# A change to a kernel

A Trainium2 kernel in raw Bass. Each change is traced through the code before it is run; then its result is given, and at the end why.

## The inputs

From the reference program:

~~~python
D_MODEL = 1024
BATCH = 1
SEQ = 256
DEPTH = 2
CHUNK = 64
N_MEM = 256
ROPE_THETA = 10000.0
LN_EPS = 1e-5
POOL_GROUPS = 4
POOL_GROUP_DIM = 128
POOL_WINDOWS = (2, 4, 8, 16)
POOL_WIDTH = POOL_GROUPS * POOL_GROUP_DIM
ATT_HEADS = 8
ATT_HEAD_DIM = 64
ATT_WIDTH = ATT_HEADS * ATT_HEAD_DIM
IDX_HEADS = 8
IDX_HEAD_DIM = 64
TOPK_MAX = 256
Q_BLOCK = 128
MEM_HEADS = 4
MEM_HEAD_DIM = 128
MEM_WIDTH = MEM_HEADS * MEM_HEAD_DIM
N_BRANCH = 3
BRANCH_WIDTH = 512
IN_WIDTHS = (POOL_WIDTH, ATT_WIDTH, ATT_WIDTH, ATT_WIDTH, IDX_HEADS * IDX_HEAD_DIM,
             IDX_HEAD_DIM, IDX_HEADS, MEM_WIDTH, N_BRANCH * D_MODEL)
D_IN = sum(IN_WIDTHS)
N_EXPERTS = 16
N_GROUPS = 4
EXPERTS_PER_GROUP = N_EXPERTS // N_GROUPS
TOP_K_EXPERTS = 2
GROUP_SCORE_TOPK = 2
D_EXPERT = 512
MOE_BLOCK = 128
DN_ALPHA = (2 * DEPTH) ** 0.25
DN_BETA = (8 * DEPTH) ** -0.25
HEAD_DIM = 64
MIX_WIDTH = D_MODEL
N_HEADS_TOTAL = MIX_WIDTH // HEAD_DIM
SWA_HEADS = N_HEADS_TOTAL // 2
WINDOW = 128
def setup_inputs(seed=0):
    out = dict(first_inputs(seed))
    for name, value in second_inputs(seed + 1).items():
        if name != "x":
            out[name + "_2"] = value
    return out
def setup_inputs(seed=0):
    import zlib
    import numpy as np
    out = dict(_drawn_inputs(seed))
    spreads = {}
    factors = {'b_in': 2.811,
     'pool_scale': 5.107,
     'norm1_2': 3.345,
     'swa_q_norm_2': 8.0,
     'swa_k_norm_2': 8.0,
     'swa_sinks_2': 8.0,
     'fox_q_norm_2': 8.0,
     'fox_k_norm_2': 8.0,
     'mlstm_i_bias_2': 64.0,
     'mlstm_out_norm_2': 7.484}
    for name, (base, spread) in spreads.items():
        noise = np.random.default_rng([zlib.crc32(name.encode()), seed]).standard_normal(out[name].shape)
        drawn = base * np.exp(spread * noise) if base else spread * noise
        out[name] = __import__('jax').numpy.asarray(drawn.astype(out[name].dtype))
    for name, factor in factors.items():
        out[name] = (out[name] * factor).astype(out[name].dtype)
    return out
~~~

## The kernel

This version passes the check below. Parts that the changes do not touch are left out, as marked.

~~~python
import numpy as np
from contextlib import ExitStack
import concourse.bass as bass
from concourse import mybir
F32 = mybir.dt.float32
F32R = mybir.dt.float32r
I32 = mybir.dt.int32
ALU = mybir.AluOpType
ACT = mybir.ActivationFunctionType
AX = mybir.AxisListType
P = 128
S = 256
TB = S // P
D = 1024
# ... lines 15 to 17 left out
N_MEM = 256
BANK = 512
POOL_GROUPS = 4
POOL_WINDOWS = (2, 4, 8, 16)
HD = 64
# ... lines 23 to 25 left out
MEM_HEADS = 4
# ... lines 27 to 30 left out
N_EXPERTS, N_GROUPS, PER_GROUP, D_EXPERT = 16, 4, 4, 512
SLOTS = 64
PAIRS = N_EXPERTS // 2
DN_ALPHA = (2 * DEPTH) ** 0.25
LN_EPS = 1e-5
SWA_HEADS, SWA_KV, FOX_HEADS, MLSTM_HEADS = 8, 2, 4, 4
# ... lines 37 to 90 left out
    def wait_ge(self, sem, value):
        if self.passed.get(sem.name, 0) < value:
            self.engine.wait_ge(sem, value)
            self.passed[sem.name] = value
class Signal:
    def __init__(self, sem, per_layer, before=0):
        self.sem, self.per_layer, self.before = sem, per_layer, before
    def at(self, l, i=0):
        return self.sem, self.before + l * self.per_layer + i + 1
    def last(self, l):
        return self.sem, self.before + (l + 1) * self.per_layer
class Steps:
    def __init__(self, lane, sem):
        self.lane, self.sem, self.count = lane, sem, 0
# ... lines 105 to 111 left out
        self.first, self.count, self.full = first, count, full
        self.freed, self.fills, self.turn, self.place = {}, [0] * count, -1, {}
    def take(self, key, freed_by, at=None):
# ... lines 115 to 121 left out
    def of(self, key):
        return self.place[key]
# ... lines 124 to 156 left out
        at = self.pieces[self.started].position
# ... lines 158 to 173 left out
    _, _, (r0, r1), (c0, c1) = piece
    return P, (r1 - r0) // P, c1 - c0
def weight_plan(first_layers, second_layers):
    plan = []
    for l in range(first_layers):
        for cut in Z_CUTS:
# ... lines 180 to 188 left out
        for a in (0, BANK):
            plan += [(w, True) for w in halves("w_out", (l,), (0, D), (a, a + BANK), "rows")]
        for pair in range(PAIRS + 1):
            if pair < PAIRS:
                for w in ("w1", "w3"):
                    both = [halves(w, (l, 2 * pair + j), (0, D), (0, D_EXPERT), "rows") for j in range(2)]
                    plan += [(both[j][half], False) for half in range(2) for j in range(2)]
            if pair:
                both = [halves("w2", (l, 2 * pair - 2 + j), (0, D_EXPERT), (0, D), "cols") for j in range(2)]
                plan += [(both[j][half], False) for half in range(2) for j in range(2)]
    for l in range(second_layers):
        for cut in Z2_CUTS:
            plan += [(w, True) for w in halves("w_in_2", (l,), (0, D), cut, "rows")]
        for a in (0, BANK):
            plan += [(w, False) for w in halves("w_out_2", (l,), (0, D), (a, a + BANK), "rows")]
        for j in range(0, D_FF + BANK, BANK):
            if j < D_FF:
                plan += [(w, True) for w in halves("w_ff1_2", (l,), (0, D), (j, j + BANK), "cols")]
            if j:
                plan += [(w, True) for w in halves("w_ff2_2", (l,), (j - BANK, j), (0, D), "cols")]
    return plan
def packed_places(plan):
    places, at = {}, 0
# ... lines 212 to 220 left out
def build_program(nc, t, out, first_layers=DEPTH, second_layers=DEPTH):
    with ExitStack() as ctx:
        def sb(name, *shape, dt=F32):
            return ctx.enter_context(nc.sbuf_tensor(name + "_sb", [P, *shape], dt))
# ... lines 225 to 227 left out
        def two_faced(name, *shape):
            width = int(np.prod(shape))
            tile = sb(name, *shape)
            rounded_face[tile.name] = nc.alloc_sbuf_tensor_at(name + "_rounded", [P, *shape], F32R,
                                                              offset=nc.sbuf_base - 4 * width)
            return tile
        def rounded(ap):
            return bass.AP(tensor=rounded_face[ap.tensor.name], offset=ap.offset, ap=ap.ap)
        def reread(ap):
            return rounded(ap).bitcast(F32)
        consts = sb("consts", CONST_WIDTH)
# ... lines 239 to 245 stand in the diff
        cut = [0]
        def part(*shape, rows=P):
            width = int(np.prod(shape))
            cut[0] += width
            assert cut[0] <= REGION
            return shaped(region[0:rows, cut[0] - width:cut[0]], *shape)
        def shaped(flat, *shape):
            return flat if len(shape) == 1 else flat.rearrange(
                "p (a b) -> p a b" if len(shape) == 2 else "p (a b c) -> p a b c", **dict(zip("abc", shape)))
# ... lines 255 to 258 left out
        bias_row = region[0:1, cut[0]:cut[0] + C_MQ]
        probs = part(8, S)
        mem_probs = part(MEM_HEADS, S)
# ... lines 262 to 264 left out
        mqT = part(MEM_HEADS, S)
# ... lines 266 to 268 left out
        mem_rows = shaped(region[:, TB * C_MQ + 4 * TB * 5 * HD:TB * C_MQ + 4 * TB * 5 * HD + TB * D], TB, D)
        memT = mergedT
        band = shaped(region[:, band_at:band_at + POOL_GROUPS * TB * S], POOL_GROUPS, TB, S)
        pool_w = shaped(region[:, band_at + POOL_GROUPS * TB * S:band_at + POOL_GROUPS * TB * S + BANK], POOL_GROUPS, P)
        norm_at = band_at + 8 * S
        norm_rows = shaped(region[:, norm_at:norm_at + 2 * D], 2, D)
        def z_probsT(h, n):
            return shaped(z[:, h // 4, C_Q + h % 4 * S:C_Q + (h % 4 + n) * S], n, S)
        cut[0] = 0
        sel = part(TB, N_EXPERTS, SLOTS)
        selT = [part(TB, P) for _ in range(2)]
        tokensT = [part(KC, 4 * SLOTS) for _ in range(2)]
        opened = [part(D_EXPERT) for _ in range(2)]
# ... lines 282 to 293 stand in the diff
        swa = dict(turned=part(TB, 10 * HD), probs=part(8, S), probsT=part(8, S), qT=part(4, S), kT=part(2, S))
        swa["scratch"] = shaped(swa["probsT"].rearrange("p h k -> p (h k)")[:, 0:TB * 10 * HD], TB, 10 * HD)
        fox = dict(turned=part(TB, 8 * HD), scratch=part(TB, 4 * HD), qT=part(2, S), kT=part(2, S),
                   probs=xT[0][:, 0:4, :], probsT=xT[0][:, 4:8, :])
        mls = dict(turned=part(TB, 4 * HD), scratch=part(TB, 8 * HD), qT=part(2, S), kT=part(2, S),
                   probs=xT[1][:, 0:4, :], probsT=xT[1][:, 4:8, :])
        squares = shaped(region[:, 0:TB * D], TB, D)
        hiddenT = [[shaped(region[:, (2 * i + k) * 4 * S + TB * D:(2 * i + k + 1) * 4 * S + TB * D], 4, S) for k in range(2)]
                   for i in range(2)]
        small = sb("small", SMALL)
        penalty = sb("penalty", TB, S)
        over = sb("over", 1, dt=I32)[0:1, :]
        bias_cols = sb("bias_cols", DEPTH, (D_IN - C_MQ) // P)
        pool_scale = sb("pool_scale", DEPTH, POOL_GROUPS)
        router_w = two_faced("router_w", KC, N_EXPERTS)
        router_parts = [two_faced("router_hi", KC, N_EXPERTS), router_w]
        router_b = sb("router_b", N_EXPERTS)
        rms_cols = sb("rms_cols", DEPTH, 2, KC)
        head_gain = sb("head_gain", DEPTH, 4, HD)
        mlstm_gain = sb("mlstm_gain", DEPTH, MLSTM_HEADS * HD)
        sinks = sb("sinks", DEPTH, SWA_HEADS)
        gate_bias = sb("gate_bias", DEPTH, 12)
        positions = sb("positions", TB, dt=I32)
        pos_cos = sb("pos_cos", TB, HALF)
        pos_sin = sb("pos_sin", TB, HALF)
        psum = ctx.enter_context(nc.psum_tensor("psum", [P, 8, BANK], F32))
        def const(name):
            at, width = CONST_AT[name]
            return consts[:, at:at + width]
        ident = const("ident")
        upto = const("upto").rearrange("p (b t) -> p b t", b=TB)
        reach_of = {n: const(n).rearrange("p (b t) -> p b t", b=TB) for n in ("dsa_reach", "swa_reach", "causal")}
        small_at, stats = [0], {}
        def row_of(r, rows):
            return ident[0:rows, r:r + 1].to_broadcast([rows, P])
        def stat(key, *shape):
            if key not in stats:
# ... lines 331 to 333 left out
                stats[key] = shaped(small[:, small_at[0] - width:small_at[0]], *shape)
# ... lines 335 to 338 left out
        dense, loose = Banks(0, 4, bank_full[0:4]), Banks(4, 4, bank_full[4:8])
        held = psum[:, 0:4, :].rearrange("p (b h) n -> p b (h n)", b=TB)
        weights_used, used_count = sem("weights_used"), [0]
        plan = weight_plan(first_layers, second_layers)
        places = packed_places([piece for piece, _ in plan])
# ... lines 344 to 348 left out
        def signal(name, per_layer):
            return Signal(sem(name), per_layer)
# ... lines 351 to 354 left out
        bias_in, mem_in, band_in, norm_in = (signal(n, 1) for n in ("bias_in", "mem_in", "band_in", "norm_in"))
        def landed(s, l, loads):
            return s.sem, 16 * loads * (l + 1)
        xT_hi, xT_lo, x_normed, x_added = (signal(n, c) for n, c in (("xT_hi", 8), ("xT_lo", 8), ("x_normed", 4), ("x_added", 8)))
        ln_aggregated, ln_rooted, ln_shifted, ln_centred = (
            signal(n, c) for n, c in (("ln_aggregated", 2), ("ln_rooted", 2), ("ln_shifted", 2), ("ln_centred", 4)))
        z_made = signal("z_made", 2 * len(Z_CUTS))
        angle_ranged, angle_made, router_hi_made, router_lo_made = (
            signal(n, c) for n, c in (("angle_ranged", 4), ("angle_made", 4), ("router_hi", 1), ("router_lo", 1)))
        iq_roped, iqT_made, ik_roped, ikT_made = (
            signal(n, c) for n, c in (("iq_roped", 2), ("iqT_made", 2), ("ik_roped", 2), ("ikT_made", 1)))
        memT_made, mk_made, mv_made, mq_made = (
            signal(n, c) for n, c in (("memT_made", 4), ("mk_made", 4), ("mv_made_sinks_exped", 2), ("mq_made", 4)))
        related, scored = signal("related", 16), signal("scored", 16)
        differ_made, pooled = signal("differ_made", 4), signal("pooled", 4)
        q_roped, qT_made = signal("q_roped", 4), signal("qT_made", 4)
        dsa_scored, dsa_lowered, dsa_exped, dsa_shared, dsa_turned, dsa_out = (
            signal(n, c) for n, c in (("scores_masked", 16), ("tops_lowered", 2), ("rows_exped", 16), ("rows_shared", 2),
                                      ("probs_turned", 6), ("values_out", 8)))
        mem_scored, mem_lowered, mem_exped, mem_shared, mem_turned, mem_out = (
            signal(n, c) for n, c in (("scores_copied", 8), ("side_tops_lowered", 2), ("side_rows_exped", 8), ("side_rows_shared", 2),
                                      ("side_probs_turned", 4), ("side_values_out", 8)))
        gate_opened, weighed, merged = signal("gate_opened", 24), signal("weighed", 24), signal("merged", 16)
# ... lines 378 to 383 stand in the diff
            signal(n, c) for n, c in (("spread", 8), ("rowsT_made", 8), ("gated", 16), ("slot_gated", 2), ("most_made", 1),
                                      ("top_made", 1), ("over_known", 1)))
        r_hi, r_lo, squared, rms_rooted, rms_shared = (
            signal(n, c) for n, c in (("r_hi", 16), ("r_lo", 16), ("squared", 4), ("rms_rooted", 2), ("rms_shared", 2)))
        z2_made = signal("z2_made", 2 * len(Z2_CUTS))
        swa_summed, swa_rooted, swa_roped, swa_qk_made = (
            signal(n, c) for n, c in (("swa_summed", 4), ("swa_rooted", 4), ("swa_roped", 2), ("swa_qk_made", 3)))
# ... lines 391 to 393 left out
        sink_lowered = signal("sink_lowered", 2)
        decay_low, decay_logged, logs_made, sums_made, keys_added, key_rows_made = (
            signal(n, 1) for n in ("decay_low", "decay_logged", "logs_made", "sums_made", "keys_added", "key_rows_made"))
        fox_summed, fox_rooted, fox_normed, fox_qk_made = (
            signal(n, c) for n, c in (("fox_summed", 4), ("fox_rooted", 4), ("fox_normed", 4), ("fox_qk_made", 2)))
# ... lines 399 to 401 left out
        mls_qk_made, mls_open, mls_gated, mls_lowered, mls_weighed, mls_floored, mls_scored, mls_turned = (
            signal(n, c) for n, c in (("mls_qk_made", 2), ("mls_open", 2), ("mls_gated", 8), ("mls_lowered", 2),
                                      ("mls_weighed", 8), ("mls_floored", 2), ("mls_scored", 8), ("mls_turned", 3)))
        mls_valued, mls_summed, mls_rooted, mls_opened, mls_y = (
            signal(n, c) for n, c in (("mls_valued", 2), ("mls_summed", 2), ("mls_rooted", 2), ("mls_opened", 2), ("mls_y", 1)))
        relued, relu_squared, hidden_hi, hidden_lo = (
            signal(n, 32) for n in ("relued", "relu_squared", "hidden_hi", "hidden_lo"))
        res_added, ff_added = signal("res_added", 4), signal("ff_added", 4)
        cos2 = const("rope_cos").rearrange("p (b d) -> p b d", b=TB)
        sin2 = const("rope_sin").rearrange("p (b d) -> p b d", b=TB)
        routed = sb("routed", 2, TB, N_EXPERTS)
        gates_w, slots = routed[:, 0, :, :], routed[:, 1, :, :]
        slot_gate = sb("slot_gate", PAIRS)
        decay_sums = sb("decay_sums", TB, 8)
        key_rows = upT[0][0:8, :]
        flat_sel = sel.rearrange("p b e s -> p b (e s)")
        def matmul(dst, lhsT, rhs, first, last):
            return nc.tensor.matmul(dst, lhsT, rhs, start=first, stop=last, skip_group_check=True)
        def product(dst, lhsT, rhs, first, last):
            if len(lhsT) == 2 and len(rhs) == 2:
                (p, dp), (q, dq) = ([rounded(o) for o in both] for both in (lhsT, rhs))
# ... lines 423 to 425 left out
            lhsT, rhs = ([reread(o) for o in both] if len(both) == 2 else both for both in (lhsT, rhs))
# ... lines 427 to 498 left out
        def pe_held(l, name, lhs, ready):
            for half in range(2):
                pieces = [ring.next() for _ in range(2)]
                for part_, piece in enumerate(pieces):
                    for b in range(TB):
                        key = (name, l, half, b)
                        if part_ == 0:
                            _, free, full = dense.take(key, x_added.at(l, half * 2 + b) if name == "mixed" else res_added.at(l, half * 2 + b),
# ... lines 507 to 572 left out
        def pe_mem_scores(l, b):
            for h in range(MEM_HEADS):
# ... lines 575 to 578 left out
                matmul(psum[:, i, 0:N_MEM], mqT[:, h, b * P:(b + 1) * P], mkT[:, h, :], True, True).then_inc(full, 1)
# ... lines 580 to 606 left out
        def tensor_mix(l):
# ... lines 608 to 663 left out
            pe_turn_probs(("mem_probs", l, 1), mem_probs, MEM_HEADS, TB, [mem_turned.at(l, 2 + n) for n in range(2)], mem_shared.at(l, 1))
# ... lines 665 to 679 left out
        def tensor_route(l):
            E = N_EXPERTS
            pe_turn_x(l, 1, [x_normed.at(l, b) for b in range(TB)])
# ... lines 683 to 686 left out
            for c in range(KC):
                last = product(psum[0:E, i, 0:S], [w[:, c, :] for w in router_parts], [o[:, c, :] for o in xT], c == 0, c == KC - 1)
# ... lines 689 to 692 left out
            for b in range(TB):
                last = nc.tensor.transpose(psum[:, i, b * E:(b + 1) * E], late_gatesT[:, b * P:(b + 1) * P], ident[0:E, 0:E])
# ... lines 695 to 698 left out
            mask = stat("mask", TB, E)
            for b in range(TB):
                for sb_ in range(b + 1):
                    last = matmul(psum[:, i, b * E:(b + 1) * E], upto[:, sb_, b * P:(b + 1) * P], mask[:, sb_, :], sb_ == 0, sb_ == b)
            last.then_inc(full, 1)
        def pe_dispatch(l, quarter):
            for c in range(0, KC, 2):
# ... lines 706 to 716 stand in the diff
            for name, freed_by in (("w1", sig_read.at(l, pair)), ("w3", rows_made.at(l, pair))):
                i, free, full = loose.take((name, l, pair), freed_by)
                for half in range(2):
                    pieces = [ring.next() for _ in range(2)]
                    pe.wait_ge(*free)
# ... lines 722 to 724 left out
                    for c in range(KC // 2):
                        for j in range(2):
                            at, k = (2 * (pair % 2) + j) * SLOTS, half * KC // 2 + c
                            last = matmul(psum[j * SLOTS:(j + 1) * SLOTS, i, :], src[:, k, at:at + SLOTS],
# ... lines 729 to 732 left out
                            ring.release(piece, loose.of((name, l, pair))[1])
                    else:
                        used(last, *pieces)
        def pe_experts_down(l, pair):
            rows, rowsT = hidden_rows[pair % 2], expertT[pair % 2]
            i, free, full = loose.take(("spread", l, pair), spread.at(l, pair))
            pe.wait_ge(*free)
            for b in range(TB):
                last = nc.tensor.transpose(psum[:, i, b * P:(b + 1) * P], flat_sel[:, b, pair * P:(pair + 1) * P], ident)
            last.then_inc(full, 1)
            i, free, full = loose.take(("rowsT", l, pair), rowsT_made.at(l, pair))
            pe.wait_ge(*rows_made.at(l, pair))
            pe.wait_ge(*free)
            for f in range(4):
                last = nc.tensor.transpose(psum[:, i, f * P:(f + 1) * P], rows[:, f * P:(f + 1) * P], ident)
            last.then_inc(full, 1)
            for half in range(2):
                pieces = [ring.next() for _ in range(2)]
                i, free, full = loose.take(("y", l, pair, half), gated.at(l, pair * 2 + half))
# ... lines 752 to 755 left out
                for f in range(4):
                    for j in range(2):
                        last = matmul(psum[j * SLOTS:(j + 1) * SLOTS, i, :], rowsT[:, f, j * SLOTS:(j + 1) * SLOTS],
                                      pieces[j].raw[:, f, :], f == 0, f == 3)
                last.then_inc(full, 1)
# ... lines 761 to 767 stand in the diff
                        _, free, full = dense.take(("experts", l, half, b), x_added.at(l, 4 + half * 2 + b), at=b * 2 + half)
# ... lines 769 to 776 stand in the diff
            E = N_EXPERTS
            pe_dispatch(l, 0)
            for pair in range(PAIRS + 1):
                if pair < PAIRS:
                    pe_experts_up(l, pair)
                if pair == 0:
                    i, free, full = loose.take(("slot_gate", l), slot_gated.last(l))
                    pe.wait_ge(*free)
                    for n in range(PAIRS):
                        for b in range(TB):
                            last = matmul(psum[:, i, n * E:(n + 1) * E], flat_sel[:, b, n * P:(n + 1) * P], gates_w[:, b, :],
                                          b == 0, b == TB - 1)
                    last.then_inc(full, 1)
                    i, free, full = loose.take(("most", l), top_made.at(l))
                    pe.wait_ge(*most_made.at(l))
                    pe.wait_ge(*free)
                    nc.tensor.transpose(psum[0:1, i, 0:P], stat("most", 1), ident).then_inc(full, 1)
                if pair:
                    pe_experts_down(l, pair - 1)
                    if pair % 2 == 1 and pair < PAIRS - 1:
                        pe_dispatch(l, (pair + 1) // 2)
                    pe_gather(l, pair - 1)
        def pe_turn_rms(l, k, ready):
            for n, c in enumerate(range(0, KC, 2)):
# ... lines 801 to 804 left out
                for j in range(2):
                    for b in range(TB):
                        last = nc.tensor.transpose(psum[:, i, j * S + b * P:j * S + (b + 1) * P], x[:, b, (c + j) * P:(c + j + 1) * P], ident)
# ... lines 808 to 857 left out
        def tensor_second(l):
# ... lines 859 to 916 left out
            for j in range(steps + 1):
# ... lines 918 to 930 left out
                if j:
                    hidden = hiddenT[(j - 1) % 2]
                    for half in range(2):
# ... lines 934 to 936 left out
                        for b in range(TB):
                            if j == 1:
                                _, free, full = dense.take(("ff", l, half, b), ff_added.at(l, half * 2 + b), at=b * 2 + half)
# ... lines 940 to 949 left out
        def round_hi(upto_piece):
            while ring.rounded_hi < min(upto_piece, len(ring.pieces)):
                piece = ring.pieces[ring.rounded_hi]
                ring.rounded_hi += 1
                if piece.split:
                    a.wait_ge(*piece.landed)
                    a.wait_ge(*ring.free_at(piece.position + 1))
                    nc.scalar.activation(rounded(piece.hi), piece.raw, ACT.Copy).then_inc(hi_made, 1)
        def act_turned(key, n, width, dst, done):
            i, full = loose.of((*key, n))
            a.wait_ge(*full)
            nc.scalar.activation(dst, psum[:, i, 0:width * S].rearrange("p (c t) -> p c t", c=width), ACT.Copy).then_inc(done.sem, 1)
        def act_probs(key, heads, key_blocks, room, done):
            count = 4 // key_blocks
            for n in range(heads * key_blocks // 4):
                i, full = loose.of((*key, n))
                a.wait_ge(*full)
                nc.scalar.activation(room(n * count, count)[:, :, 0:key_blocks * P],
                                     psum[:, i, :].rearrange("p (h k) -> p h k", h=count), ACT.Copy).then_inc(done.sem, 1)
        def act_values(key, pairs, dst, done):
            for pair in range(pairs):
                i, full = loose.of((*key, pair))
                a.wait_ge(*full)
                nc.scalar.activation(dst(pair), psum[:, i, 0:P], ACT.Copy).then_inc(done.sem, 1)
# ... lines 974 to 981 left out
        def act_xT(l, phase):
            for b in range(TB):
                for c in range(0, KC, 4):
                    i, full = loose.of(("xT", l, phase * 4 + b * 2 + c // 4))
                    a.wait_ge(*full)
                    nc.scalar.activation(rounded(xT[0][:, c:c + 4, b * P:(b + 1) * P]),
                                         psum[:, i, :].rearrange("p (c t) -> p c t", c=4), ACT.Copy).then_inc(xT_hi.sem, 1)
# ... lines 989 to 997 left out
        def act_norm(l, phase):
            moments, root, minus = stat("ln_moments", TB, 2), stat("ln_root", TB), stat("ln_minus", TB)
            a.wait_ge(*ln_aggregated.at(l, phase))
            nc.scalar.activation(root, moments[:, :, 1], ACT.Sqrt, bias=const("ln_eps")).then_inc(ln_rooted.sem, 1)
            a.wait_ge(*ln_shifted.at(l, phase))
            for b in range(TB):
                nc.scalar.activation(x[:, b, :], x[:, b, :], ACT.Identity, bias=minus[:, b:b + 1],
                                     scale=root[:, b:b + 1]).then_inc(ln_centred.sem, 1)
        def scalar_mix(l):
            first = ring_first[l]
            def cut(n):
                round_hi(first + 2 * n + 5)
                c0, c1 = Z_CUTS[n]
                for b in range(TB):
                    i, full = dense.of(("z", l, n, b))
                    a.wait_ge(*full)
                    nc.scalar.activation(z[:, b, c0:c1], psum[:, i, 0:c1 - c0], ACT.Copy).then_inc(z_made.sem, 1)
            def index(b, heads):
                keys = (b + 1) * P
                for h in heads:
# ... lines 1018 to 1022 left out
                    nc.scalar.activation(turned[:, h % 4 // 2, h % 2 * keys:(h % 2 + 1) * keys], psum[:, i, 0:keys], ACT.Relu,
                                         scale=HD ** -0.5).then_inc(related.sem, 1)
            def pool_out(groups):
                for n in groups:
# ... lines 1027 to 1029 left out
                    nc.scalar.activation(branchT[:, n, :], psum[:, i, 0:S], ACT.Copy,
                                         scale=pool_scale[:, l, n:n + 1]).then_inc(pooled.sem, 1)
            def key_piece(n):
                for h in (2 * n, 2 * n + 1):
                    i, full = dense.of(("mk", l, h))
                    a.wait_ge(*full)
                    nc.scalar.activation(mkT[:, h, :], psum[:, i, 0:S], ACT.Copy).then_inc(mk_made.sem, 1)
# ... lines 1037 to 1047 left out
            def mem_out_rows(b):
                for h in range(MEM_HEADS):
                    i, full = loose.of(("mem_out", l, b, h))
                    a.wait_ge(*full)
                    nc.scalar.activation(branchT[:, 8 + h, b * P:(b + 1) * P], psum[:, i, 0:P], ACT.Copy).then_inc(mem_out.sem, 1)
# ... lines 1053 to 1055 left out
            if l == 0:
# ... lines 1057 to 1060 left out
                nc.scalar.activation(rounded(router_parts[0][:, :, :]), router_w[:, :, :], ACT.Copy).then_inc(router_hi_made.sem, 1)
# ... lines 1062 to 1081 left out
            for b in range(TB):
                i, full = dense.of(("mv", l, b))
                a.wait_ge(*full)
                nc.scalar.activation(mv[:, b, :], psum[:, i, :], ACT.Copy).then_inc(mv_made.sem, 1)
# ... lines 1086 to 1092 left out
            act_exps(mem_probs, MEM_HEADS, N_MEM, softmax_stats("mem", 0, MEM_HEADS), mem_lowered.at(l, 0), P ** -0.5, mem_exped)
            merge(0, 1)
            act_exps(probs, DSA_HEADS, P, softmax_stats("dsa", 0, DSA_HEADS), dsa_lowered.at(l, 0), HD ** -0.5, dsa_exped)
            act_probs(("mem_probs", l, 0), MEM_HEADS, TB, mem_room, mem_turned)
# ... lines 1097 to 1099 left out
            act_exps(mem_probs, MEM_HEADS, N_MEM, softmax_stats("mem", 1, MEM_HEADS), mem_lowered.at(l, 1), P ** -0.5, mem_exped)
# ... lines 1101 to 1103 left out
            act_probs(("mem_probs", l, 1), MEM_HEADS, TB, mem_room, mem_turned)
# ... lines 1105 to 1118 left out
            for c in range(4):
                a.wait_ge(*merged.at(l, 8 + 2 * c + 1))
                a.wait_ge(*dense.of(("branch", l, 2, 7))[1])
                nc.scalar.activation(rounded(xT[0][:, 2 * c:2 * c + 2, :]), mergedT[:, 2 * c:2 * c + 2, :], ACT.Copy).then_inc(merged_hi.sem, 1)
            act_norm(l, 0)
# ... lines 1124 to 1129 stand in the diff
            def dispatch_out(quarter):
                for c in range(0, KC, 2):
                    i, full = loose.of(("dispatch", l, quarter * 4 + c // 2))
                    a.wait_ge(*full)
                    nc.scalar.activation(tokensT[quarter % 2][:, c:c + 2, :], psum[:, i, :].rearrange("p (c t) -> p c t", c=2),
                                         ACT.Copy).then_inc(dispatched.sem, 1)
            dispatch_out(0)
            for pair in range(PAIRS + 1):
                if pair < PAIRS:
                    i, full = loose.of(("w1", l, pair))
                    a.wait_ge(*full)
                    if pair > 1:
                        a.wait_ge(*sig_read.at(l, pair - 2))
                    nc.scalar.activation(opened[pair % 2], psum[:, i, :], ACT.Sigmoid).then_inc(sig_made.sem, 1)
# ... lines 1144 to 1153 stand in the diff
            gain = rms_cols[:, l, k, :]
            a.wait_ge(params_in, 16 * PARAM_LOADS)
            for n, c in enumerate(range(0, KC, 2)):
                i, full = loose.of(("rT", l, k, n))
                a.wait_ge(*full)
                for j in range(2):
                    nc.scalar.activation(rounded(xT[0][:, c + j, :]), psum[:, i, j * S:(j + 1) * S], ACT.Copy,
                                         scale=gain[:, c + j:c + j + 1]).then_inc(r_hi.sem, 1)
# ... lines 1162 to 1167 left out
            nc.scalar.activation(share, sums, ACT.Sqrt, bias=const("rms_eps"), scale=1.0 / D).then_inc(rms_rooted.sem, 1)
        def act_root(name, n, heads, summed, rooted, l):
            a.wait_ge(*summed.at(l, n))
            nc.scalar.activation(stat(f"{name}_root{n}", heads), stat(f"{name}_squares{n}", heads), ACT.Sqrt, bias=const("rms_eps"),
                                 scale=1.0 / HD).then_inc(rooted.sem, 1)
# ... lines 1173 to 1184 left out
        def scalar_second(l):
            first = ring_first[2 + l]
            share = stat("rms_share", TB)
            def cut(n):
                round_hi(first + 2 * n + 5)
                c0, c1 = Z2_CUTS[n]
                for b in range(TB):
# ... lines 1192 to 1194 left out
                    nc.scalar.activation(z2[:, b, c0:c1], psum[:, i, 0:c1 - c0], ACT.Copy, scale=share[:, b:b + 1]).then_inc(z2_made.sem, 1)
            def room(which):
                return lambda h, n: which["probsT"][:, h:h + n, :]
            act_rms(l, 0, [ff_added.last(l - 1)] if l else [x_normed.at(first_layers - 1, 2), x_normed.at(first_layers - 1, 3)])
# ... lines 1199 to 1214 left out
            nc.scalar.activation(low, low, ACT.Exp, scale=-1.0).then_inc(*acs.next())
            acs.settle()
            nc.scalar.activation(low, low, ACT.Ln, bias=const("one")).then_inc(decay_logged.sem, 1)
# ... lines 1218 to 1246 left out
            for j in range(D_FF // BANK):
                round_hi(up_first + 4 * j + 5)
                for f in range(4):
# ... lines 1250 to 1256 left out
                    nc.scalar.activation(rounded(hiddenT[j % 2][0][:, f, :]), upT[f % 2][:, :], ACT.Copy).then_inc(hidden_hi.sem, 1)
            round_hi(up_first + 4 * D_FF // BANK)
        def round_lo(upto_piece):
            while ring.rounded_lo < min(upto_piece, len(ring.pieces)):
                piece = ring.pieces[ring.rounded_lo]
                ring.rounded_lo += 1
                if piece.split:
                    v.wait_ge(hi_made, piece.split_count)
                    nc.vector.tensor_tensor(rounded(piece.raw), piece.raw, reread(piece.hi), ALU.subtract).then_inc(lo_made, 1)
        def vec_xT(l, phase):
            for b in range(TB):
                for c in range(0, KC, 4):
# ... lines 1269 to 1272 left out
                    nc.vector.tensor_tensor(rounded(lo), psum[:, i, :].rearrange("p (c t) -> p c t", c=4), reread(hi),
                                            ALU.subtract).then_inc(xT_lo.sem, 1)
        def vec_rope(src, dst, cos, sin, heads, tmp):
# ... lines 1276 to 1286 left out
            nc.vector.tensor_tensor(d[:, :, lo], d[:, :, lo], m[:, :, lo], ALU.subtract).then_inc(*vs.next())
            return nc.vector.tensor_tensor(d[:, :, hi], d[:, :, hi], m[:, :, hi], ALU.add)
        def vec_lowered(name, b, tops, scale, lowered):
            minus, _ = softmax_stats(name, b, tops.shape[1])
            nc.vector.tensor_scalar(minus, tops, -scale, None, ALU.mult).then_inc(lowered.sem, 1)
        def vec_shares(name, b, scores, heads, keys, shared):
            _, sums = softmax_stats(name, b, heads)
# ... lines 1294 to 1299 left out
        def vec_angles():
# ... lines 1301 to 1309 left out
            for b in range(TB):
# ... lines 1311 to 1313 left out
                for n, quarter in ((0, 0.0), (1, 0.25)):
                    r = stat(f"angle{2 * b + n}", HALF)
                    vs.settle()
                    nc.vector.tensor_scalar(turns, ang, 1.0 / two_pi, quarter, ALU.mult, ALU.add).then_inc(*vs.next())
# ... lines 1318 to 1320 left out
                    nc.vector.tensor_scalar(k, k, magic, None, ALU.subtract).then_inc(*vs.next())
# ... lines 1322 to 1341 left out
        def vec_norm(l, phase, name):
            stats_, moments, root, minus = stat("ln_stats", TB, 2, 6), stat("ln_moments", TB, 2), stat("ln_root", TB), stat("ln_minus", TB)
            for half in range(2):
                cols = slice(half * BANK, (half + 1) * BANK)
                for b in range(TB):
                    _, full = dense.of((name, l, half, b))
# ... lines 1348 to 1351 left out
                    nc.vector.bn_stats(stats_[:, b, half, :], x[:, b, cols]).then_inc(*vs.next())
# ... lines 1353 to 1360 left out
            for b in range(TB):
# ... lines 1362 to 1365 left out
                nc.vector.tensor_tensor(x[:, b, :], x[:, b, :], norm_rows[:, 1, :], ALU.add).then_inc(x_normed.sem, 1)
        def vector_mix(l):
# ... lines 1368 to 1404 left out
            def mem_scores(b):
                tops = stat(f"mem_tops{b}", MEM_HEADS)
                for h in range(MEM_HEADS):
                    i, full = loose.of(("mem", l, b, h))
                    v.wait_ge(*full)
                    nc.vector.reduce_max(tops[:, h:h + 1], psum[:, i, 0:N_MEM], AX.X).then_inc(*vs.next())
                    nc.vector.tensor_copy(mem_probs[:, h, :], psum[:, i, 0:N_MEM]).then_inc(mem_scored.sem, 1)
# ... lines 1412 to 1439 left out
            if l == 0:
                vec_angles()
                v.wait_ge(*router_hi_made.at(0))
                nc.vector.tensor_tensor(rounded(router_parts[1][:, :, :]), router_w[:, :, :], reread(router_parts[0][:, :, :]),
                                        ALU.subtract).then_inc(router_lo_made.sem, 1)
# ... lines 1445 to 1503 left out
            for c in range(4):
                v.wait_ge(*merged_hi.at(l, c))
                nc.vector.tensor_tensor(rounded(xT[1][:, 2 * c:2 * c + 2, :]), mergedT[:, 2 * c:2 * c + 2, :],
                                        reread(xT[0][:, 2 * c:2 * c + 2, :]), ALU.subtract).then_inc(merged_lo.sem, 1)
            vec_norm(l, 0, "mixed")
        def vector_route(l):
            E = N_EXPERTS
# ... lines 1511 to 1516 stand in the diff
            v.wait_ge(*scores_made.at(l))
            v.wait_ge(params_in, 16 * PARAM_LOADS)
            def step(ins):
                ins.then_inc(*vs.next())
                vs.settle()
            step(nc.vector.tensor_tensor(biased, scores, router_b[:, :].unsqueeze(1).to_broadcast(bc), ALU.add))
# ... lines 1523 to 1527 left out
            best, chosen, top_, top_g = stat("best", TB, N_GROUPS), stat("chosen", TB, N_GROUPS), stat("top", TB), stat("top_g", TB)
            step(nc.vector.reduce_max(best.rearrange("p b g -> p (b g)"), pairs, AX.X))
            def first_of(values, width, dst):
                row = [P, TB, width]
                ranks = const("descend")[:, E - width:E].unsqueeze(1).to_broadcast(row)
                step(nc.vector.reduce_max(top_, values, AX.X))
                step(nc.vector.tensor_tensor(dst, values, top_.unsqueeze(2).to_broadcast(row), ALU.is_equal))
                step(nc.vector.tensor_tensor(dst, dst, ranks, ALU.mult))
                step(nc.vector.reduce_max(top_g, dst, AX.X))
                step(nc.vector.tensor_tensor(dst, ranks, top_g.unsqueeze(2).to_broadcast(row), ALU.is_equal))
            first_of(best, N_GROUPS, chosen)
            step(nc.vector.tensor_scalar(chosen, chosen, 1.0, -OUT_OF_REACH, ALU.subtract, ALU.mult))
            step(nc.vector.tensor_tensor(
                grouped, grouped, chosen.rearrange("p b g -> p (b g)").unsqueeze(2).to_broadcast([P, TB * N_GROUPS, PER_GROUP]),
                ALU.add))
            first_of(biased, E, hot)
            step(nc.vector.scalar_tensor_tensor(biased, hot, TAKEN, biased, ALU.mult, ALU.add))
            first_of(biased, E, mask)
# ... lines 1546 to 1549 left out
            step(nc.vector.reciprocal(top_, top_))
            step(nc.vector.tensor_tensor(gates_w, ordered, top_.unsqueeze(2).to_broadcast(bc), ALU.mult))
            i, full = loose.of(("order", l))
            v.wait_ge(*full)
            nc.vector.tensor_tensor(slots, psum[:, i, 0:TB * E].rearrange("p (b e) -> p b e", b=TB), mask, ALU.mult).then_inc(slots_made.sem, 1)
            v.wait_ge(*slots_made.at(l, 0))
# ... lines 1556 to 1562 stand in the diff
            for pair in range(PAIRS + 1):
                if pair < PAIRS:
                    sig, rows = opened[pair % 2], hidden_rows[pair % 2]
                    i, _ = loose.of(("w1", l, pair))
                    v.wait_ge(*sig_made.at(l, pair))
# ... lines 1568 to 1574 left out
                if pair == 0:
                    nc.vector.reduce_max(stat("most", 1), slots.rearrange("p b e -> p (b e)"), AX.X).then_inc(most_made.sem, 1)
                    i, full = loose.of(("slot_gate", l))
                    v.wait_ge(*full)
                    for j in range(2):
                        nc.vector.tensor_copy(slot_gate[j * SLOTS:(j + 1) * SLOTS, :],
                                              psum[j * SLOTS:(j + 1) * SLOTS, i, j:PAIRS * E:E + 2]).then_inc(slot_gated.sem, 1)
                    i, full = loose.of(("most", l))
                    top1 = stat("most_of_all", 1)[0:1, :]
                    v.wait_ge(*full)
                    nc.vector.reduce_max(top1, psum[0:1, i, 0:P], AX.X).then_inc(top_made.sem, 1)
                    v.wait_ge(*top_made.at(l))
# ... lines 1587 to 1598 stand in the diff
                i, full = loose.of(("rT", l, k, n))
                for j in range(2):
                    v.wait_ge(*r_hi.at(l, k * 8 + c + 1))
                    nc.vector.scalar_tensor_tensor(rounded(xT[1][:, c + j, :]), psum[:, i, j * S:(j + 1) * S], gain[:, c + j:c + j + 1],
                                                   reread(xT[0][:, c + j, :]), ALU.mult, ALU.subtract).then_inc(r_lo.sem, 1)
# ... lines 1604 to 1606 left out
        def vec_head_norm(name, n, l, src, dst, heads, gain, scale, sq, summed, rooted):
# ... lines 1608 to 1616 left out
            nc.vector.tensor_tensor(d, s, root.unsqueeze(2).to_broadcast([P, heads, HD]), ALU.mult).then_inc(*vs.next())
            vs.settle()
            by = gain if len(gain.shape) == 3 else gain.unsqueeze(1).to_broadcast([P, heads, HD])
            return nc.vector.scalar_tensor_tensor(d, d, scale, by, ALU.mult, ALU.mult)
        def vector_second(l):
# ... lines 1622 to 1639 left out
            def swa_scores(b):
                keys = (b + 1) * P
                tops, sink = stat(f"swa_tops{b}", SWA_HEADS), sinks[:, l, :]
                for h in range(SWA_HEADS):
                    i, full = loose.of(("swa", l, b, h))
                    v.wait_ge(*full)
                    nc.vector.tensor_tensor_reduce(
                        out=swa["probs"][:, h, 0:keys], in0=psum[:, i, 0:keys], in1=reach_of["swa_reach"][:, b, 0:keys], scale=1.0,
# ... lines 1648 to 1655 left out
            def swa_shares(b):
                _, sums = softmax_stats("swa", b, SWA_HEADS)
# ... lines 1658 to 1662 left out
            def decays():
# ... lines 1664 to 1674 left out
                nc.vector.scalar_tensor_tensor(logs, pre, 0.0, low, ALU.min, ALU.subtract).then_inc(logs_made.sem, 1)
            def decay_keys():
# ... lines 1677 to 1683 left out
                nc.vector.tensor_tensor(keys_add[:, :, 4:8], inp, decay_sums[:, :, 4:8], ALU.subtract).then_inc(keys_added.sem, 1)
# ... lines 1685 to 1783 left out
            for half in range(2):
                cols = slice(half * BANK, (half + 1) * BANK)
                for b in range(TB):
                    v.wait_ge(*dense.of(("attended", l, half, b))[1])
                    nc.vector.tensor_tensor(x[:, b, cols], x[:, b, cols], held[:, b, cols], ALU.add).then_inc(res_added.sem, 1)
# ... lines 1789 to 1793 left out
            for j in range(D_FF // BANK):
                round_lo(up_first + 4 * j + 5)
                for f in range(4):
# ... lines 1797 to 1801 left out
                    nc.vector.tensor_tensor(rounded(hiddenT[j % 2][1][:, f, :]), kept, reread(hiddenT[j % 2][0][:, f, :]),
                                            ALU.subtract).then_inc(hidden_lo.sem, 1)
            round_lo(up_first + 4 * D_FF // BANK)
            vs.settle()
            for half in range(2):
                cols = slice(half * BANK, (half + 1) * BANK)
# ... lines 1808 to 1813 left out
        def pool_layer_inputs(l):
# ... lines 1815 to 1820 left out
            if l:
                g.wait_ge(*x_normed.at(l - 1, 3))
# ... lines 1823 to 1847 left out
        def gpsimd_first(l):
# ... lines 1849 to 1851 left out
            g.wait_ge(*x_normed.at(l, 1))
# ... lines 1853 to 1859 left out
        def late_tokens(l):
# ... lines 1861 to 1877 left out
            with nc.If(more > 0):
                bank = [psum[:, 4 + i, :] for i in range(4)]
                rounds = [(e, f) for e in range(N_EXPERTS) for f in range(4)]
                def late_vector():
# ... lines 1882 to 1884 left out
                    nc.vector.tensor_scalar(late_rest, slots, SLOTS - 0.5, None, ALU.is_gt).then_inc(vec_done, 1)
                    w.wait_ge(vec_done, 1)
                    nc.vector.tensor_tensor(late_rest, late_rest, gates_w, ALU.mult).then_inc(vec_done, 1)
# ... lines 1888 to 1937 left out
                def late_sync():
# ... lines 1939 to 1941 left out
                    for n, (e, f) in enumerate(rounds):
                        cols = slice(f * P, (f + 1) * P)
# ... lines 1944 to 1957 left out
        ring_first, at = [], 0
# ... lines 1959 to 2012 left out
~~~

## The check

Each version is built for the chip and then run in the instruction-level simulator with its race detector on. The run must end, and the outputs must be finite and agree with the reference within bounds. A version can fail by a data race, a semaphore race, a deadlock, NaN or inf, wrong values, a read of memory that it has not written, or a refusal by the build. The simulator fills memory that was never written with NaN and refuses most reads of bytes that still belong to an earlier tile.

## Change 1, to the kernel above

~~~diff
--- before.py
+++ after.py
@@ -239,7 +239,7 @@
         slots_of_ring = [two_faced(f"ring{i}", KC * BANK // 2) for i in range(RING)]
         x = sb("x", TB, D)
         xT = [two_faced("xT_hi", KC, S), two_faced("xT_lo", KC, S)]
-        mkT = sb("mkT", MEM_HEADS, N_MEM)
+        mkT = two_faced("mkT", MEM_HEADS, N_MEM)
         mv = sb("mv", TB, BRANCH)
         upT = [sb(f"upT{i}", S) for i in range(2)]
         region = two_faced("region", REGION)
@@ -282,12 +282,16 @@
         hidden_rows = [part(D_EXPERT) for _ in range(2)]
         expertT = [part(4, P) for _ in range(2)]
         expert_out = [part(D) for _ in range(2)]
+        late_w_at = cut[0]
         late_w = [part(KC, P), part(KC, P), part(D)]
         late_gate = part(S)
         late_up = [part(S), part(S)]
         late_gatesT = part(S, rows=N_EXPERTS)
         late_rest = part(TB, N_EXPERTS)
         assert cut[0] <= norm_at
+        x_upper = shaped(region[:, norm_at + 2 * D:norm_at + 2 * D + TB * D], TB, D)
+        x_lower = shaped(region[:, late_w_at:late_w_at + TB * D], TB, D)
+        y_lower_rows = [late_w[2], mkT.rearrange("p h n -> p (h n)")]
         cut[0] = 0
         z2 = part(TB, IN2)
         yT = part(KC, S)
@@ -378,6 +382,7 @@
         merged_hi, merged_lo = signal("merged_hi", 4), signal("merged_lo", 4)
         router_opened, scores_made, mask_made, slots_made, sel_made = (
             signal(n, c) for n, c in (("router_opened", 1), ("scores_made", 1), ("mask_made", 1), ("slots_made", 2), ("sel_made", 2)))
+        x_upper_made, x_lower_made, y_upper_made = (signal(n, c) for n, c in (("x_upper", 2), ("x_lower", 2), ("y_upper", 16)))
         dispatched, sig_made, sig_read, rows_made = (
             signal(n, c) for n, c in (("dispatched", 16), ("sig_made", 8), ("sig_read", 8), ("rows_made", 8)))
         spread, rowsT_made, gated, slot_gated, most_made, top_made, over_known = (
@@ -706,11 +711,15 @@
                 n = quarter * 4 + c // 2
                 i, free, full = loose.take(("dispatch", l, n), dispatched.at(l, n))
                 pe.wait_ge(*sel_made.last(l))
+                pe.wait_ge(*x_upper_made.last(l))
+                pe.wait_ge(*x_lower_made.last(l))
                 pe.wait_ge(*free)
                 for j in range(2):
                     for b in range(TB):
-                        last = matmul(psum[:, i, j * S:(j + 1) * S], x[:, b, (c + j) * P:(c + j + 1) * P],
-                                      flat_sel[:, b, quarter * S:(quarter + 1) * S], b == 0, b == TB - 1)
+                        chosen = rounded(flat_sel[:, b, quarter * S:(quarter + 1) * S])
+                        matmul(psum[:, i, j * S:(j + 1) * S], rounded(x_lower[:, b, (c + j) * P:(c + j + 1) * P]), chosen, b == 0, False)
+                        last = matmul(psum[:, i, j * S:(j + 1) * S], rounded(x_upper[:, b, (c + j) * P:(c + j + 1) * P]), chosen, False,
+                                      b == TB - 1)
                 last.then_inc(full, 1)
         def pe_experts_up(l, pair):
             src = tokensT[pair // 2 % 2]
@@ -761,7 +770,7 @@
                 for piece in pieces:
                     ring.release(piece, loose.of(("y", l, pair, half))[1])
         def pe_gather(l, pair):
-            sT, y = selT[pair % 2], expert_out[pair % 2]
+            sT, y, y_rest = selT[pair % 2], expert_out[pair % 2], y_lower_rows[pair % 2]
             for half in range(2):
                 for b in range(TB):
                     if pair == 0:
@@ -769,8 +778,9 @@
                         pe.wait_ge(*free)
                     pe.wait_ge(*spread.at(l, pair))
                     pe.wait_ge(*gated.at(l, pair * 2 + half))
-                    last = matmul(held[:, b, half * BANK:(half + 1) * BANK], sT[:, b, :], y[:, half * BANK:(half + 1) * BANK],
-                                  pair == 0, pair == PAIRS - 1)
+                    cols = slice(half * BANK, (half + 1) * BANK)
+                    matmul(held[:, b, cols], rounded(sT[:, b, :]), rounded(y_rest[:, cols]), pair == 0, False)
+                    last = matmul(held[:, b, cols], rounded(sT[:, b, :]), rounded(y[:, cols]), False, pair == PAIRS - 1)
                     if pair == PAIRS - 1:
                         last.then_inc(bank_full[b * 2 + half], 1)
         def tensor_experts(l):
@@ -1124,6 +1134,9 @@
         def scalar_experts(l):
             E = N_EXPERTS
             act_xT(l, 1)
+            for b in range(TB):
+                a.wait_ge(*x_normed.at(l, b))
+                nc.scalar.activation(rounded(x_upper[:, b, :]), x[:, b, :], ACT.Copy).then_inc(x_upper_made.sem, 1)
             i, full = loose.of(("router", l))
             a.wait_ge(*full)
             nc.scalar.activation(late_gatesT, psum[0:E, i, 0:S], ACT.Sigmoid).then_inc(router_opened.sem, 1)
@@ -1144,10 +1157,17 @@
                 if pair:
                     i, full = loose.of(("spread", l, pair - 1))
                     a.wait_ge(*full)
-                    nc.scalar.activation(selT[(pair - 1) % 2].rearrange("p b t -> p (b t)"), psum[:, i, 0:S], ACT.Copy).then_inc(spread.sem, 1)
+                    nc.scalar.activation(rounded(selT[(pair - 1) % 2].rearrange("p b t -> p (b t)")), psum[:, i, 0:S], ACT.Copy).then_inc(spread.sem, 1)
                     i, full = loose.of(("rowsT", l, pair - 1))
                     a.wait_ge(*full)
                     nc.scalar.activation(expertT[(pair - 1) % 2].rearrange("p f s -> p (f s)"), psum[:, i, :], ACT.Copy).then_inc(rowsT_made.sem, 1)
+                    y = expert_out[(pair - 1) % 2]
+                    for half in range(2):
+                        i, full = loose.of(("y", l, pair - 1, half))
+                        a.wait_ge(*full)
+                        a.wait_ge(*slot_gated.last(l))
+                        nc.scalar.activation(rounded(y[:, half * BANK:(half + 1) * BANK]), psum[:, i, :], ACT.Copy,
+                                             scale=slot_gate[:, pair - 1:pair]).then_inc(y_upper_made.sem, 1)
                     if pair % 2 == 1 and pair < PAIRS - 1:
                         dispatch_out((pair + 1) // 2)
         def act_rms(l, k, ready):
@@ -1511,6 +1531,9 @@
             scores, biased, mask, ordered, hot = (stat(w, TB, E) for w in ("scores", "biased", "mask", "ordered", "hot"))
             bc = [P, TB, E]
             vec_xT(l, 1)
+            for b in range(TB):
+                v.wait_ge(*x_upper_made.at(l, b))
+                nc.vector.tensor_tensor(rounded(x_lower[:, b, :]), x[:, b, :], reread(x_upper[:, b, :]), ALU.subtract).then_inc(x_lower_made.sem, 1)
             i, full = loose.of(("scores", l))
             v.wait_ge(*full)
             nc.vector.tensor_copy(scores.rearrange("p b e -> p (b e)"), psum[:, i, 0:TB * E]).then_inc(scores_made.sem, 1)
@@ -1556,7 +1579,7 @@
             nc.vector.tensor_scalar(slots, slots, -1.0, None, ALU.add).then_inc(slots_made.sem, 1)
             v.wait_ge(*slots_made.at(l, 1))
             for b in range(TB):
-                nc.vector.tensor_tensor(sel[:, b, :, :], const("slot").unsqueeze(1).to_broadcast([P, E, SLOTS]),
+                nc.vector.tensor_tensor(rounded(sel[:, b, :, :]), const("slot").unsqueeze(1).to_broadcast([P, E, SLOTS]),
                                         slots[:, b, :].unsqueeze(2).to_broadcast([P, E, SLOTS]), ALU.is_equal).then_inc(sel_made.sem, 1)
         def vector_experts(l):
             E = N_EXPERTS
@@ -1587,12 +1610,13 @@
                     nc.vector.tensor_scalar(over, top1, SLOTS - 0.5, None, ALU.is_gt).then_inc(over_known.sem, 1)
                     v.wait_ge(*slot_gated.last(l))
                 if pair:
-                    y = expert_out[(pair - 1) % 2]
+                    y, y_rest = expert_out[(pair - 1) % 2], y_lower_rows[(pair - 1) % 2]
                     for half in range(2):
-                        i, full = loose.of(("y", l, pair - 1, half))
-                        v.wait_ge(*full)
-                        nc.vector.tensor_scalar(y[:, half * BANK:(half + 1) * BANK], psum[:, i, :], slot_gate[:, pair - 1:pair], None,
-                                                ALU.mult).then_inc(gated.sem, 1)
+                        i, _ = loose.of(("y", l, pair - 1, half))
+                        cols = slice(half * BANK, (half + 1) * BANK)
+                        v.wait_ge(*y_upper_made.at(l, (pair - 1) * 2 + half))
+                        nc.vector.scalar_tensor_tensor(rounded(y_rest[:, cols]), psum[:, i, :], slot_gate[:, pair - 1:pair], reread(y[:, cols]),
+                                                       ALU.mult, ALU.subtract).then_inc(gated.sem, 1)
         def vec_rms(l, k):
             gain = rms_cols[:, l, k, :]
             for n, c in enumerate(range(0, KC, 2)):
~~~

### Trace

1. Hunks in order.
- `mkT` becomes `two_faced`: same 4·256 floats, plus an F32R face.
- Views: `x_upper` (region, `norm_at+2D`, 2048 floats), `x_lower` (region, `late_w_at`, 2048 floats), `y_lower_rows` = `late_w[2]` and flattened `mkT`.
- Signals `x_upper` 2, `x_lower` 2, `y_upper` 16 per layer.
- `pe_dispatch`: two more waits; two F32R matmuls per (j, b) into a loose bank.
- `pe_gather`: two F32R matmuls per (half, b) into `held` banks 0..3.
- `scalar_experts`: writes `x_upper`; writes `selT` rounded; writes the upper part of `y` from the loose bank.
- `vector_route`: writes `x_lower`; `sel` is written rounded.
- `vector_experts`: writes `y_rest` instead of `y`, from PSUM minus the upper part.

2. Placement of `x_lower`. The cut before `late_w` is sel 2·16·64=2048, selT 512, tokensT 2·8·256=4096, opened 1024, hidden_rows 1024, expertT 1024, expert_out 2048: 11776. So `x_lower` is 11776..13824, exactly `late_w[0]` and `late_w[1]`. `late_w[2]` is 13824..14848. `late_gatesT`, which ScalarE writes early, starts at 14848+256+512=15616. There is no overlap with `x_lower` or `y_lower_rows[0]`.

3. Placement of `x_upper`. It starts where `norm_rows` (2·D) ends, so the norm reload cannot touch it. Does it end inside REGION? `norm_at` is at least 15904, so the end is at least 20000; REGION and `band_at` are in omitted lines, and the total cannot be formed. This remains an unseen point.

4. What else lives under `x_upper` and `x_lower` when they are written? ScalarE waits `x_normed.at(l, b)`, values 4l+1 and 4l+2, incremented at the end of `vec_norm(l, 0, "mixed")`. That norm consumes the `mixed` banks, which need `merged_hi` and `merged_lo`; mix-phase readers feeding those are finished. The next phase's pool loads wait for the `experts` banks of the layer before, and the band and `pool_w` loads also for `x_normed.at(l - 1, 3)`: after the expert sums, hence after the last dispatch. The waits in front of the second block's loads are not all printed.

5. `x` itself. ScalarE reads normalized `x` after `x_normed`. VectorE reads `x` and the upper part after `v.wait_ge(*x_upper_made.at(l, b))`. The later change to `x` waits for the gather's bank_full, and PE reached it only after `x_lower_made.last(l)`. Both reads precede the write through semaphores.

6. Dispatch accumulation. For j=0: b=0 lower has start True, b=0 upper False, b=1 lower False, b=1 upper stop. For j=1, start True clears bits over the whole bank, but the j=0 group in columns 0..255 is already finished and its data stay. All four lhsT slices are [128,128] and `chosen` is [128,256]. Both operands are F32R, and all three producers write through `rounded(...)`.

7. Is anything now reading `sel` in a harmful way? `pe_experts_down` transposes `flat_sel` and the slot gate multiplies by it through the plain face. The bytes are 0.0 and 1.0, exact in either type, written before `sel_made`, which dispatch on PE already waited for. `selT` likewise holds exact 0 and 1, so it needs no lower part.

8. Gather accumulation. Bank b·2+half is its own accumulator. Pair 0: `y_rest` with start True, then `y` with False. Pair 3: both False. Pair 7: `y_rest` has stop False, `y` has stop True and the increment. Every product is added once, and no second group is open in these banks.

9. The PSUM read of `y` by two engines. ScalarE waits for the bank's full value and increments `y_upper`; VectorE waits `y_upper_made.at(l, (pair-1)*2+half)`: pair 1 half 0 is 16l+1, pair 4 half 1 is 16l+8, pair 8 half 1 is 16l+16. Removed was VectorE's own wait on `full`; the ScalarE wait carries it. The bank is freed by `gated`, after both reads. Simultaneous reads of one bank, which the Trainium skill's PSUM page calls a collision even for two readers, are therefore excluded.

10. Reuse of `expert_out` and `y_lower_rows`. For pair 2, ScalarE writes `expert_out[0]`, last read by gather(0). PE issues gather(0) before down(2), and MATMULs complete in program order by the skill's TensorE page; the `y` bank's full value for pair 2 therefore follows the old reads. VectorE's `y_rest` write inherits it through `y_upper`. PE's `gated` wait covers `y_rest` directly and `y` through the chain.

11. `mkT` as `y_lower_rows[1]`. First write is at pair 1, long after `pe_mem_scores`, whose results flowed into `merged`. Next layer, ScalarE rewrites it after the `mk` full value, whose matmul follows the last gather. The read of memory keys happens only after `mk_made` is renewed. Naming: the rearranged view keeps tensor `mkT_sb`, now a key of `rounded_face`. That a tensor handle itself offers `rearrange` is not shown by another use in these lines.

12. Operand legality. `scalar_tensor_tensor` has one PSUM input, a [P,1] SBUF scalar and one SBUF tensor, output F32R, the same form as `vec_rms`. ScalarE Copy with a `[P,1]` scale is also the form of `pool_out`. `slot_gate` is awaited with `slot_gated.last(l)`, 2(l+1), before ScalarE reads it.

13. Deadlock? ScalarE in iteration pair: w1(pair), spread, rowsT, then y0, y1, then dispatch_out. PE: up(pair), spread, rowsT, y0, y1, dispatch, gather. The orders agree. With four loose banks in turn, y0 and y1 need the banks of w1 and w3, freed by `sig_read` and `rows_made` of the current pair, which VectorE does before its `gated` work. Dispatch's third bank was y0's: it needs `gated`, which needs only `y_upper`, already issued before `dispatch_out`. At pair 0 VectorE's slot gate depends on nothing ScalarE delays. At pair 8 there is no w1 and only down(7) and gather(7) remain. In the route, `x_upper` precedes the router wait on ScalarE and `x_lower` follows `vec_xT`; no cycle.

14. Late path. `late_w` is loaded inside `nc.If(more > 0)` only. Lines 1861 to 1877, which decide what it waits for, are left out. If taken, its loads must follow gather(6) and the dispatches; this cannot be decided here.

15. Values. Upper plus lower keeps nearly all fp32 bits, the method already used for `xT`, and the selectors are exact. No lower-times-lower term exists to be missed.

16. Weighing: no printed line yields a certain fault. The riskiest new access is `mkT` holding the odd pairs' lower rows; the `gated` wait and PE order close it. Remaining risk lies in the unseen REGION bound, the late path and the handle's `rearrange`. The forecast is a pass.

Verdict before the run: it passes the check (chance of passing: 77 in 100).

### Result

The version read memory that it had not written, or went out of bounds.

~~~text
RuntimeError: Attempt to read data for sbuf tensor region_sb (id: 35) accessed memory that's potentially conflicting with
  - region_rounded_61 (line 231, 
~~~

## Trying a fix

The message, cut after "line 231, ", names no reading instruction. It says that a read through region_sb touched bytes held by region_rounded_61; line 231 is the alloc_sbuf_tensor_at in two_faced. The change writes sel through rounded(sel[:, b, :, :]), so those bytes pass to the rounded face. The dispatch reads them through rounded(...). Then, at pair 0, the slot_gate matmul reads flat_sel through the plain face, and the transposes of pe_experts_down do so later: step 7 looked at the values there, not the face. A repair can read sel as F32 through its rounded face, as product does with reread. The slot_gate matmul needs it, and the patch gives it to the transposes too; flat_sel itself must stay plain, because the dispatch looks up its tensor name in rounded_face. selT, y, y_rest, x_upper and x_lower already have matching readers.

~~~diff
--- before.py
+++ after.py
@@ -748,5 +748,5 @@
             pe.wait_ge(*free)
             for b in range(TB):
-                last = nc.tensor.transpose(psum[:, i, b * P:(b + 1) * P], flat_sel[:, b, pair * P:(pair + 1) * P], ident)
+                last = nc.tensor.transpose(psum[:, i, b * P:(b + 1) * P], reread(flat_sel[:, b, pair * P:(pair + 1) * P]), ident)
             last.then_inc(full, 1)
             i, free, full = loose.take(("rowsT", l, pair), rowsT_made.at(l, pair))
@@ -795,5 +795,5 @@
                     for n in range(PAIRS):
                         for b in range(TB):
-                            last = matmul(psum[:, i, n * E:(n + 1) * E], flat_sel[:, b, n * P:(n + 1) * P], gates_w[:, b, :],
+                            last = matmul(psum[:, i, n * E:(n + 1) * E], reread(flat_sel[:, b, n * P:(n + 1) * P]), gates_w[:, b, :],
                                           b == 0, b == TB - 1)
                     last.then_inc(full, 1)
~~~

Both printed plain reads of sel now go through the face that wrote it, with dtype F32 as before, so values, semaphores, counts and space stay as they are. The first refusal should be gone. It may have hidden another: a left-out reader of sel, a late load into late_w beside the last dispatch, or a stale read under x_upper in a later layer. None of these shows in the printed lines, so a pass is the likelier outcome. Chance of passing: 77 in 100.

The patched version passed the check.

The run confirms that reading `sel` under its rounded face satisfies the check; the patched version was not run on a chip. The patch only quiets the check: `reread` names the same bytes with the same dtype, so the program does the same as before. It gives up nothing of the change, neither overlap nor precision. Neither hunk was tested alone, so the run does not prove that each was needed.

## Why change 1 failed

The rule, from the message and the stated check, is that most reads of bytes must be made under the tensor that wrote them last. Before the change, the writer and the readers of `sel` all used the plain face.

Not run on a chip. By the code, the reads hit the same bytes holding 0.0 or 1.0, after PE waited for `sel_made.last(l)`, so only the checker objects.

The trace in hindsight. Step 7 went wrong. It reached the exact place and closed it with "The bytes are 0.0 and 1.0, exact in either type". It assumed that equal bytes and a met semaphore suffice, and did not ask which tensor owns them in the simulator. Step 16 carried this on: its "no printed line yields a certain fault" was false, and its list of remaining risks left out the two reads of `flat_sel`.

The printed code showed the answer. Existing reads as F32 after a rounded write use `reread`, such as `reread(xT[0][:, c + j, :])` and `reread(piece.hi)`. The diff itself does so for `x_upper` and `y`, leaving the two `flat_sel` reads as the exceptions.

Step 11 left open whether a tensor handle offers `rearrange`, and step 3 whether the region is long enough. The repair touches neither, and the patched version passes, so in the simulated run neither stops the kernel. The sums of step 2 recount correctly.

To carry over. When a change moves a buffer's write to an aliasing face of the same bytes, list every later reader, including those outside the diff, and check that each reads through the face that wrote last; for most reads equal bits and a met semaphore do not satisfy this simulator.
